# A change to a kernel

A Trainium2 kernel in Tile. Each change is traced through the code before it is run; then its result is given, and at the end why.

## The inputs

From the reference program:

~~~python
D_MODEL = 1024
BATCH = 1
SEQ = 1024
DEPTH = 1
HEAD_DIM = 64
N_HEADS = D_MODEL // HEAD_DIM
N_FOX_HEADS = N_HEADS // 2
N_SB_HEADS = N_HEADS - N_FOX_HEADS
FOX_WIDTH = N_FOX_HEADS * HEAD_DIM
SB_WIDTH = N_SB_HEADS * HEAD_DIM
MIX_WIDTH = FOX_WIDTH + SB_WIDTH
IN_COLS = 3 * FOX_WIDTH + N_FOX_HEADS + 3 * SB_WIDTH
D_FF = ((8 * D_MODEL // 3 + 127) // 128) * 128
CONV_WIDTH = 3
BLOCK_Q = 128
EPS = 1e-6
kernel_name = "hybrid_fox_stickbreaking_convffn"
_drawn_inputs = setup_inputs
def setup_inputs(seed: int = 0) -> dict:
    key = jax.random.key(seed)
    ks = jax.random.split(key, 13)
    f32 = jnp.float32
    x = jax.random.normal(ks[0], (BATCH, SEQ, D_MODEL), f32)
    attn_norm_g = 1.0 + 0.05 * jax.random.normal(ks[1], (DEPTH, D_MODEL), f32)
    w_in = jax.random.normal(ks[2], (DEPTH, D_MODEL, IN_COLS), f32) * D_MODEL ** -0.5
    forget_bias = (jnp.linspace(1.0, 6.0, N_FOX_HEADS, dtype=f32)[None, :]
                   + 0.1 * jax.random.normal(ks[3], (DEPTH, N_FOX_HEADS), f32))
    fox_out_g = 1.0 + 0.05 * jax.random.normal(ks[4], (DEPTH, FOX_WIDTH), f32)
    sb_out_g = 1.0 + 0.05 * jax.random.normal(ks[5], (DEPTH, SB_WIDTH), f32)
    w_out = jax.random.normal(ks[6], (DEPTH, MIX_WIDTH, D_MODEL), f32) * MIX_WIDTH ** -0.5
    ffn_norm_g = 1.0 + 0.05 * jax.random.normal(ks[7], (DEPTH, D_MODEL), f32)
    w_up = jax.random.normal(ks[8], (DEPTH, D_MODEL, 2 * D_FF), f32) * D_MODEL ** -0.5
    conv_w = jax.random.normal(ks[9], (DEPTH, CONV_WIDTH, 2 * D_FF), f32) * CONV_WIDTH ** -0.5
    conv_b = 0.02 * jax.random.normal(ks[10], (DEPTH, 2 * D_FF), f32)
    w_down = jax.random.normal(ks[11], (DEPTH, D_FF, D_MODEL), f32) * D_FF ** -0.5
    final_norm_g = 1.0 + 0.05 * jax.random.normal(ks[12], (D_MODEL,), f32)
    return {"x": x, "attn_norm_g": attn_norm_g, "w_in": w_in, "forget_bias": forget_bias,
            "fox_out_g": fox_out_g, "sb_out_g": sb_out_g, "w_out": w_out,
            "ffn_norm_g": ffn_norm_g, "w_up": w_up, "conv_w": conv_w, "conv_b": conv_b,
            "w_down": w_down, "final_norm_g": final_norm_g}
def setup_inputs(seed=0):
    import zlib
    import numpy as np
    out = dict(_drawn_inputs(seed))
    spreads = {}
    factors = {'conv_b': 5.135}
    for name, (base, spread) in spreads.items():
        noise = np.random.default_rng([zlib.crc32(name.encode()), seed]).standard_normal(out[name].shape)
        drawn = base * np.exp(spread * noise) if base else spread * noise
        out[name] = __import__('jax').numpy.asarray(drawn.astype(out[name].dtype))
    for name, factor in factors.items():
        out[name] = (out[name] * factor).astype(out[name].dtype)
    return out
~~~

## The kernel

This version passes the check below. Parts that the changes do not touch are left out, as marked.

~~~python
from contextlib import ExitStack
from functools import partial
import concourse.bass as bass
import concourse.tile as tile
from concourse import mybir
from concourse.masks import make_identity
from concourse._compat import with_exitstack
F32 = mybir.dt.float32
F32R = mybir.dt.float32r
BF16 = mybir.dt.bfloat16
AF = mybir.ActivationFunctionType
ALU = mybir.AluOpType
PSUM = bass.MemoryType.PSUM
DRAM = bass.MemoryType.DRAM
P = 128
D = 1024
T = 1024
KT = D // P
TB = T // P
NPAIR = 8
NFOX = 4
DFF = 2816
NJ = DFF // P
NPRE = 3
KN = (4, 3, 3)
NCH = len(KN)
PLAIN = 2 * sum(KN)
EPS = 1e-6
NEG = -1.0e30
SCALE = 0.125
CHUNKS = {
# ... lines 32 to 40 left out
C_GA, C_GO, C_GF, C_GL, C_CB, C_CW = 0, 8, 16, 24, 32, 32 + 2 * NJ
NCOL = 32 + 8 * NJ
PORD = ("a11", "s2", "a22", "a12", "s1", "s3", "s4")
PORD_D = ("a11", "a22", "s1", "s2", "a12", "s4", "s3")
ONTO = {"s2": "a11", "s4": "s1", "s3": "a11"}
LO_UP = ("s3", "s1")
LO_FIRST = ("a11", "a22", "a12")
ORDER, ORDER_LAST = (0, 1, 3, 2), (0, 1, 3, 2)
LAG, LEAD, RATE, PAUSE, TRC = 3, 40.0, 1.327, 12.0, 0.67
UA = 3
PARTS = ((0, 512), (512, 256), (768, 256))
NORM_AT = ((1, 3), (2, 3), (3, 0))
ROWS_AT = ((1, 6), (2, 6), (3, 1))
FINISH_AT = ((3, 0), (3, 1), (3, 3))
POOL_ROWS = (1, 3, 5, 7)
def f32(ap):
    return ap.bitcast(F32)
@with_exitstack
def layer(ctx, tc, xT, wqk, wv0, wv, wout, wup, wdn, cols, fbias, yT):
    nc = tc.nc
    act = nc.scalar.activation
    ctx.enter_context(tc.manual_schedule(engines={mybir.EngineType.SP}))
    const = ctx.enter_context(tc.tile_pool(name="const", bufs=1))
    dram = ctx.enter_context(tc.tile_pool(name="dram", bufs=1, space=DRAM))
    wraw = ctx.enter_context(tc.tile_pool(name="wraw", bufs=2, side="right"))
    wspl = ctx.enter_context(tc.tile_pool(name="wspl", bufs=3, side="right"))
    ident = const.tile([P, P], F32, name="ident")
    identb = const.tile([P, P], BF16, name="identb")
    ones = const.tile([P, 1], F32, name="ones")
    mask_f = const.tile([P, P], BF16, name="mask_f")
    mask_s = const.tile([P, P], BF16, name="mask_s")
    def constants():
        make_identity(nc, ident)
        nc.vector.tensor_copy(identb, ident)
        nc.vector.memset(ones, 1.0)
        maskw = stg.tile([P, P], F32, name="maskw", tag="full")
        nc.gpsimd.memset(maskw, 0.0)
        nc.gpsimd.affine_select(maskw, maskw, pattern=[[-1, P]], compare_op=ALU.is_ge,
                                fill=NEG, base=0, channel_multiplier=1)
        nc.vector.tensor_copy(mask_f, maskw)
        nc.gpsimd.affine_select(maskw, maskw, pattern=[[-1, P]], compare_op=ALU.is_ge,
                                fill=NEG, base=-1, channel_multiplier=1)
        nc.vector.tensor_copy(mask_s, maskw)
    warm = const.tile([P, 1], F32, name="warm")
    nc.vector.memset(warm, 0.0)
    act(warm, warm, AF.Square)
    col = const.tile([P, NCOL], F32, name="col")
    nc.scalar.dma_start(col, cols)
    fb = const.tile([P, 8], F32, name="fb")
    nc.scalar.dma_start(fb, fbias.to_broadcast([P, 8]))
    rst = const.tile([P, TB], F32, name="rst")
    rg = [const.tile([P, TB], F32, name=f"rg{g}") for g in range(2)]
    ss = [const.tile([P, TB], F32, name=f"ss{g}") for g in range(2)]
    def gcol(base, k):
        return col[:, base + k:base + k + 1]
    wq = []
    class W:
        def __init__(self, src, n, pieces=4, act=False):
            self.act = act
            self.src, self.n, self.pieces, self.done = src, n, pieces, 0
            self.raw = self.hi = self.lo = None
            self.pool, self.tag, self.own = wspl, "w", False
            self.index = len(wq)
            wq.append(self)
        def dma(self, a=0, b=None):
            if self.raw is None:
                self.raw = wraw.tile([P, 1056], F32, name="wraw")
            elif a == 0:
                return
            b = b or self.n
            nc.sync.dma_start(self.raw[:, a:b], self.src[:, a:b])
        def split(self, upto):
            if self.done == 0 and upto > 0:
                self.dma()
                self.hi = self.pool.tile([P, self.n if self.own else 1056], F32R, name=self.tag + "h")
                self.lo = self.pool.tile([P, self.n if self.own else 1056], F32R, name=self.tag + "l")
            while self.done < upto:
# ... lines 118 to 124 left out
                self.done += 1
        def get(self):
            self.split(self.pieces)
            return self.hi, self.lo
        def ahead(self, frac):
            for d in (1, 2):
                if self.index + d < len(wq):
                    n = wq[self.index + d]
                    n.dma()
                    if d == 1:
                        n.split(min(n.pieces, int(frac * n.pieces + 0.01)))
    def mm3(ps, ah, al, bh, bl, start, stop, more=False):
        nc.tensor.matmul(ps, ah, bh, start=start, stop=False, skip_group_check=more)
        nc.tensor.matmul(ps, ah, bl, start=False, stop=False, skip_group_check=more)
        nc.tensor.matmul(ps, al, bh, start=False, stop=stop, skip_group_check=more)
    small = ctx.enter_context(tc.tile_pool(name="small", bufs=4))
    def rsqrt_mean(out, ssum, n, width):
        v = small.tile([P, TB], F32, name="rs_v")[:, :n]
        s = small.tile([P, TB], F32, name="rs_s")[:, :n]
        nc.vector.tensor_scalar(v, ssum, 1.0 / width, EPS, ALU.mult, ALU.add)
        act(s, v, AF.Sqrt)
        nc.vector.reciprocal(s, s)
        t = small.tile([P, TB], F32, name="rs_t")[:, :n]
        nc.vector.tensor_tensor(t, s, s, ALU.mult)
        nc.vector.tensor_tensor(t, t, v, ALU.mult)
        nc.vector.tensor_scalar(t, t, -0.5, 1.5, ALU.mult, ALU.add)
        nc.vector.tensor_tensor(out, s, t, ALU.mult)
    def col_sums(ps, sq, ntb):
        for tb in range(ntb):
            nc.tensor.matmul(ps[:, tb:tb + 1], sq[:, tb * P:(tb + 1) * P], ones,
                             start=True, stop=True)
    def spread(ps, r, tb0, n):
        for j in range(n):
            nc.tensor.transpose(ps[:, j * P:(j + 1) * P],
                                r[:, tb0 + j:tb0 + j + 1].to_broadcast([P, P]), ident)
    def flat(ap):
        return ap.rearrange("p k c -> p (k c)")
    w_qk, w_v, w_o, w_up = {}, {}, {}, {}
    for p in range(NPAIR):
        if p and p % 2 == 0:
            for kh in range(2):
                w_v[p + kh] = W(flat(wv[p // 2 - 1, kh]), 1024)
# ... lines 167 to 178 left out
    ps_p = ctx.enter_context(tc.tile_pool(name="ps_p", bufs=2, space=PSUM))
    qkd = [dram.tile([2, P, T], F32, name=f"qkd{u}") for u in range(2 * NPAIR)]
    vd = [dram.tile([2, T, 2, P], F32, name=f"vd{j}") for j in range(NPAIR // 2)]
    od = [dram.tile([P, T], F32, name=f"od{p}") for p in range(NPAIR)]
    nfd = dram.tile([8, T], F32, name="nfd")
    x2d = [[dram.tile([P, 512], F32, name=f"x2d{m}_{c}") for c in range(2)] for m in range(KT)]
    x2f = [[dram.tile([P, 512], F32, name=f"x2f{m}_{c}") for c in range(2)] for m in range(KT)]
    td = [[dram.tile([P, 512], F32, name=f"td{p}_{i}") for i in range(7)] for p in range(NJ // 2)]
    xpool = ExitStack()
    xgp = xpool.enter_context(tc.tile_pool(name="xgp", bufs=1, side="right"))
    xh = [xgp.tile([P, T], F32R, name=f"xh{k}") for k in range(KT)]
    xl = [xgp.tile([P, T], F32R, name=f"xl{k}") for k in range(KT)]
    attn = ExitStack()
    stg = ctx.enter_context(tc.tile_pool(name="stg", bufs=2))
    rbc = const.tile([P, T], F32, name="rbc")
    qks = ExitStack()
    vsp = qks.enter_context(tc.tile_pool(name="vsp", bufs=3))
    def evac_qk(u, c, ps, pool=None):
        pool = pool or stg
        full = pool.tile([P, 512], F32, name="full")
        nc.vector.scalar_tensor_tensor(full, ps, SCALE if u % 2 == 0 else 1.0,
                                       rbc[:, c * 512:(c + 1) * 512], op0=ALU.mult, op1=ALU.mult)
        hl = pool.tile([P, 2, 512], F32R, name="hl")
        nc.scalar.copy(hl[:, 0, :], full)
        eng = nc.gpsimd if pool is stg else nc.vector
        eng.tensor_tensor(hl[:, 1, :], full, f32(hl[:, 0, :]), ALU.subtract)
        nc.sync.dma_start(qkd[u][:, :, c * 512:(c + 1) * 512].rearrange("h p t -> p h t"), f32(hl))
    def wslice(t, k, n=P):
        return t[:, k * n:(k + 1) * n]
    def qk_unit(u):
        w = w_qk[u]
        box = {}
        def step(c, k):
            if k == 0:
                box[c] = ps_p.tile([P, 512], F32, name="pj")
            wh, wl = w.get()
            sl = slice(c * 512, (c + 1) * 512)
            mm3(box[c], wslice(wh, k), wslice(wl, k), xh[k][:, sl], xl[k][:, sl],
                k == 0, k == KT - 1)
            w.ahead((c * KT + k + 1) / (2 * KT))
            if k == KT - 1:
                evac_qk(u, c, box[c])
# ... lines 221 to 223 left out
    yf = const.tile([P, TB, 8], F32, name="yf")
    def v_quarter(j):
        n = 264 if j == 0 else 256
        box = {}
        def step(tb, k0):
            if k0 == 0:
                box[tb] = ps_p.tile([P, 512], F32, name="pj")
            ps = box[tb]
            sl = slice(tb * P, (tb + 1) * P)
            for k in range(k0, k0 + 2):
                wh, wl = w_v[2 * j + k // 4].get()
                h = wslice(wh, k % 4, n)
                l = wslice(wl, k % 4, n)
                nc.tensor.matmul(ps[:, :n], xh[k][:, sl], h, start=(k == 0), stop=False)
                nc.tensor.matmul(ps[:, :n], xh[k][:, sl], l, start=False, stop=False)
                nc.tensor.matmul(ps[:, :n], xl[k][:, sl], h, start=False, stop=(k == KT - 1))
            if tb > 0:
                w_v[2 * j + 1].ahead((tb * KT + k0 + 2 - KT) / (TB * KT - KT))
            if k0 < KT - 2:
                return
            vs = vsp.tile([P, 2, 4, 64], F32R, name="vs")
# ... lines 245 to 258 left out
    def forget_gate():
        def t(name):
            return small.tile([P, TB * 8], F32, name=name, bufs=1)
# ... lines 262 to 274 left out
    def forget_scan(pool, nm):
        l = fgt["l"]
        nf = stg.tile([8, T], F32, name="nf", tag="hl")
        for c2 in range(2):
            ps = pool.tile([P, 512], F32, name=nm)
# ... lines 280 to 282 left out
            lt = stg.tile([8, 512], F32, name="lt", tag="full")
# ... lines 284 to 287 left out
    with tc.tile_pool(name="ps_0", bufs=6, space=PSUM) as ps0, \
            tc.tile_pool(name="st0", bufs=4) as st0:
        sqa = st0.tile([P, T], F32, name="sqa", bufs=1)
        psq = {}
        xr = []
        for k in range(KT):
            xr.append(st0.tile([P, T], F32, name=f"xr{k}", bufs=1))
# ... lines 295 to 303 left out
        for k in range(KT):
# ... lines 305 to 312 left out
            else:
                sq = st0.tile([P, T], F32, name="sq", bufs=2)
# ... lines 315 to 319 left out
        for k in range(KT):
            if k == KT - 1:
                pss = ps0.tile([P, 512], F32, name="p0")
                col_sums(pss, sqa, TB)
                rsqrt_mean(rst, pss[:, :TB], TB, D)
            for u in range(2):
                wh, wl = w_qk[u].get()
                for c in range(2):
                    if k == 0:
                        psq[u, c] = ps0.tile([P, 512], F32, name="p0")
# ... lines 330 to 334 left out
        for c in range(2):
            pb = ps0.tile([P, 512], F32, name="p0")
# ... lines 337 to 341 left out
    fp = qks.enter_context(tc.tile_pool(name="fp", bufs=2))
    qkp = qks.enter_context(tc.tile_pool(name="qkp", bufs=2))
    vp = qks.enter_context(tc.tile_pool(name="vp", bufs=2))
    bcp = attn.enter_context(tc.tile_pool(name="bcp", bufs=1))
    ptp = attn.enter_context(tc.tile_pool(name="ptp", bufs=2))
    pp = attn.enter_context(tc.tile_pool(name="pp", bufs=4))
    op = attn.enter_context(tc.tile_pool(name="op", bufs=1))
    ps_s = attn.enter_context(tc.tile_pool(name="ps_s", bufs=3, space=PSUM))
    ps_t = attn.enter_context(tc.tile_pool(name="ps_t", bufs=2, space=PSUM))
    ps_o = attn.enter_context(tc.tile_pool(name="ps_o", bufs=1, space=PSUM))
    NQ = 2
    oacc = bcp.tile([P, T], F32, name="oacc")
    qi = []
    ptl = [[bcp.tile([P, 512], F32R, name=f"pt{n}{i}") for n in "hl"] for i in range(2)]
# ... lines 356 to 362 left out
    def defer(n, f):
        pend.append([n, f])
    def tick():
        run = []
        for e in pend:
            e[0] -= 1
            if e[0] < 0:
                run.append(e)
        for e in run:
            pend.remove(e)
            e[1]()
    def load_head(p, hb):
        while fill["ready"] < p:
            step_fill()
        h0 = hb * 64
        q = qkp.tile([P, T], F32R, name="q")
        kh = qkp.tile([P, T], F32R, name="kh")
        kl = qkp.tile([P, T], F32R, name="kl")
        nc.sync.dma_start(f32(q), qkd[2 * p][:, h0:h0 + 64, :])
        for s, t in enumerate((kh, kl)):
            for r in (0, 64):
                nc.sync.dma_start(f32(t[r:r + 64]), qkd[2 * p + 1][s, h0:h0 + 64, :])
        heads[p, hb] = [q, kh, kl, None, None]
    def load_v(p, hb):
        vt = vp.tile([P, TB, P], F32R, name="vt")
        nc.sync.dma_start(f32(vt), vd[p // 2][p % 2, :, hb, :].rearrange("(b t) c -> t b c", t=P))
        heads[p, hb][3] = vt
        if p < NFOX:
            fbt = fp.tile([P, T + 1], F32, name="fbt")[:, :T]
            hd = 2 * p + hb
            nc.sync.dma_start(fbt, nfd[hd:hd + 1, :].to_broadcast([P, T]))
            heads[p, hb][4] = fbt
        if hb == 0:
            heads["o", p] = op.tile([P, T], F32, name="ot")
    def score(p, hb, i, ws):
# ... lines 398 to 400 left out
        w = pp.tile([P, T], F32, name="w")
        ws[i] = w
        m = None
        if not fox:
            if len(qi) < NQ:
                qi.append(fp.tile([P, T + 1], F32, name="fbt"))
# ... lines 407 to 409 left out
        for c0, cn in CHUNKS[i]:
            s = ps_s.tile([P, 512], F32, name="s")
            qb = q[:, i * P:(i + 1) * P]
            diag = c0 <= i * P < c0 + cn
            nc.tensor.matmul(s[:, :cn], qb, kh[:, c0:c0 + cn], start=True, stop=False)
            nc.tensor.matmul(s[:, :cn], qb, kl[:, c0:c0 + cn], start=False, stop=not diag)
            if diag:
                o = i * P - c0
                nc.tensor.matmul(s[:, o:o + P], identb, mask_f if fox else mask_s,
                                 start=False, stop=True)
            un = min(cn, n - c0)
            if fox:
                m2 = small.tile([P, 1], F32, name="m")
                nc.vector.tensor_tensor_reduce(
                    out=w[:, c0:c0 + un], in0=s[:, :un], in1=fbt[:, c0:c0 + un], scale=-1.0,
                    scalar=3.0e38 if m is None else m, op0=ALU.add, op1=ALU.min, accum_out=m2)
                m = m2
            else:
                act(qt[:, T - n + c0:T - n + c0 + un], s[:, :un], AF.Sigmoid, scale=-1.0)
                act(w[:, c0:c0 + un], s[:, :un], AF.Sigmoid)
        if fox:
            l = small.tile([P, 1], F32, name="l")
            act(w[:, :n], w[:, :n], AF.Exp, scale=-1.0, bias=m, accum_out=l)
            def rest():
                nc.vector.reciprocal(l, l)
                nc.gpsimd.tensor_scalar(w[:, :n], w[:, :n], l, 1.0, ALU.mult, ALU.mult)
        else:
            def rest():
                rev = slice(T - 1, T - n - 1 if n < T else None, -1)
                nc.vector.tensor_tensor_scan(qt[:, rev], qt[:, rev], qt[:, rev], 1.0, ALU.mult, ALU.bypass)
                nc.gpsimd.tensor_tensor(w[:, :n], w[:, :n], qt[:, T - n + 1:T + 1], ALU.mult)
        defer(0, rest)
    def trans(g, mm, ws, box):
        last = mm == g
        z = P if last else 0
        tp = ps_t.tile([P, 512], F32, name="tp")
        for a, kb in enumerate((2 * mm + 1, 2 * mm)):
            for b in range(2):
                if kb > 2 * g + b:
                    continue
                nc.tensor.transpose(tp[:, a * 256 + b * P:a * 256 + (b + 1) * P],
                                    ws[2 * g + b][:, kb * P:(kb + 1) * P], ident)
        if last:
            ph, pl = ptl[count[1] % 2]
            count[1] += 1
        else:
            ph = ptp.tile([P, 512], F32R, name="ph")
            pl = ptp.tile([P, 512], F32R, name="pl")
# ... lines 458 to 460 left out
    def pv(p, hb, g, mm, box):
        vt = heads[p, hb][3]
        if mm == 0:
            box["o"] = ps_o.tile([P, 256], F32, name="o")
        o = box["o"]
        ph, pl = box[mm]
        for a, kb in enumerate((2 * mm + 1, 2 * mm)):
            sl = slice(a * 256, (a + 1) * 256)
            nc.tensor.matmul(o, vt[:, kb, :], ph[:, sl], start=(mm == 0 and a == 0), stop=False)
            nc.tensor.matmul(o, vt[:, kb, :], pl[:, sl], start=False, stop=(mm == g and a == 1))
        if mm == g:
            h0 = hb * 64
            r, r2 = slice(h0, h0 + 64), slice(64 - h0, 128 - h0)
            ot = heads["o", p]
            def fold():
                tm = op.tile([P, 256], F32, name="tm")
                nc.vector.tensor_copy(tm[r], o[r2])
                nc.vector.tensor_tensor(ot[r, g * 256:(g + 1) * 256], o[r], tm[r], ALU.add)
            defer(0, fold)
    def finish(p):
        ot = heads["o", p]
        g = 0 if p < NFOX else 1
        def go():
# ... lines 484 to 490 left out
            sq = pp.tile([P, T], F32, name="osq", tag="w")
# ... lines 492 to 495 left out
            if p == NFOX - 1:
                defer(12, partial(sums, oacc, ps_p, "pj"))
            elif p == NPAIR - 1:
                fill["sums"] = partial(sums, oacc)
        def sums(sq, pool, nm):
            pss = pool.tile([P, 512], F32, name=nm)
            col_sums(pss, sq, TB)
            rsqrt_mean(rg[g], pss[:, :TB], TB, D // 2)
        defer(0, go)
    def attention_stream():
        hs = [(p, hb) for p in range(NPAIR) for hb in range(2)]
        prev = []
        yield 0, partial(load_v, 0, 0)
        for n, (p, hb) in enumerate(hs):
            ws = {}
            order = ORDER_LAST if n == len(hs) - 1 else ORDER
            for gi, g in enumerate(order):
                if gi == 1 and n + 1 < len(hs):
                    yield 0, partial(load_head, *hs[n + 1])
                    yield 0, partial(load_v, *hs[n + 1])
# ... lines 516 to 523 left out
                for mm in range(g + 1):
                    prev.append(pvs[mm])
                    prev += tr[mm + LAG:mm + LAG + 1]
                if n == len(hs) - 1:
                    if gi == 1:
                        prev += [(0, partial(load_og, 4)), (0, partial(load_og, 5))]
# ... lines 530 to 536 left out
    def group_spread(g, dst, pool, nm):
        for c in range(2):
            pb = pool.tile([P, 512], F32, name=nm)
            spread(pb, rg[g], 4 * c, 4)
            nc.scalar.copy(dst[:, c * 512:(c + 1) * 512], pb)
    def load_og(p, last=False):
        if p == NPAIR - 1:
            raw = heads["o", p]
        else:
            raw = stg.tile([P, T], F32, name="oraw", tag="hl")
            nc.sync.dma_start(raw, od[p])
        pool = fill["ogp"] if p < NFOX else fill["ogs"]
        hi = pool.tile([P, T], F32R, name=f"ogh{p}")
        lo = pool.tile([P, T], F32R, name=f"ogl{p}")
        act(hi, raw, AF.Copy, scale=gcol(C_GO, p))
        nc.vector.scalar_tensor_tensor(lo, raw, gcol(C_GO, p), f32(hi), op0=ALU.mult, op1=ALU.subtract)
        fill["og"][p] = (hi, lo)
    def open_out():
        xpool.close()
        fill["ogs"] = osx.enter_context(tc.tile_pool(name="ogs", bufs=1, side="right"))
        fill["ogp"] = ogf.enter_context(tc.tile_pool(name="ogp", bufs=1, side="right"))
        group_spread(0, rbc, ps_p, "pj")
        fill["og"] = {}
        for p in range(4):
            load_og(p)
    def out_step(part, m, c, k, ps):
        og = fill["og"]
        sl = slice(c * 512, (c + 1) * 512)
        w = w_o[part, m // 2]
        wh, wl = w.get()
        kk = (m % 2) * 4 + k
        oh, ol = og[k if part == 0 else 4 + k]
        mm3(ps, wslice(wh, kk), wslice(wl, kk), oh[:, sl], ol[:, sl], k == 0, k == 3)
        return w, sl
    def fox_out():
        box = {}
        def step(m, c, k):
            if c == 0 and k == 0:
                box["x"] = stg.tile([P, T], F32, name="xin", tag="hl")
                nc.sync.dma_start(box["x"], xT[m * P:(m + 1) * P, :])
            if k == 0:
                box["p"] = ps_p.tile([P, 512], F32, name="pj")
            w, sl = out_step(0, m, c, k, box["p"])
            w.ahead(((m % 2) * 8 + c * 4 + k + 1) / 16)
            if k == 3:
                t = stg.tile([P, 512], F32, name="t1", tag="full")
# ... lines 583 to 589 left out
    def fill_stream():
        yield from v_quarter(0)
        yield 0, forget_gate
        for p in range(1, NPAIR):
# ... lines 594 to 596 left out
            if p == 1:
                yield 0, partial(forget_scan, ps_p, "pj")
            yield from qk_unit(2 * p + 1)
            yield 0, partial(fill.__setitem__, "ready", p)
        yield 0, open_out
        yield PAUSE, lambda: None
        yield from fox_out()
    fs = fill_stream()
    tf = ta = 0.0
    def step_fill():
        nonlocal tf
        nxt = next(fs, None)
        if nxt is None:
            return False
        tf += nxt[0]
        nxt[1]()
        return True
    def fill_to(t):
        while tf < t and step_fill():
            pass
    fill_to(10.0)
# ... lines 618 to 627 left out
    for m in range(2):
        box[m] = ps_p.tile([P, 512], F32, name="pj")
    for k in range(4):
        out_step(1, 0, 0, k, box[0])
    w_o[1, 0].ahead(0.5)
    fill["sums"](ps_t, "tp")
    for k in range(4):
        out_step(1, 1, 0, k, box[1])
    w_o[1, 0].ahead(1.0)
    group_spread(1, rbc, ps_s, "s")
    attn.close()
    qks.close()
    ogf.close()
    x2x = ExitStack()
    b1p = ctx.enter_context(tc.tile_pool(name="b1p", bufs=1))
    sp_ = ctx.enter_context(tc.tile_pool(name="sp_", bufs=1))
    x2p = x2x.enter_context(tc.tile_pool(name="x2p", bufs=1))
    ps_u = ctx.enter_context(tc.tile_pool(name="ps_u", bufs=6, space=PSUM))
    def halves(pool, name):
        return [[pool.tile([P, 512], F32R, name=f"{name}{n}{k}") for n in "hl"] for k in range(4)]
    b11, b21 = halves(b1p, "b11"), halves(b1p, "b21")
    x2 = {}
    def load_x2(m, c):
        x2[m, c] = x2p.tile([P, 512], F32, name=f"x2_{m}_{c}")
        nc.sync.dma_start(x2[m, c], x2d[m][c])
    for m in range(4):
        load_x2(m, 0)
    turn = [0]
    def bank():
        turn[0] += 1
        if (turn[0] - 1) % 8 < 6:
            return ps_u.tile([P, 512], F32, name="u")
        return ps_p.tile([P, 512], F32, name="pj")
    def norm_cols(sqs, n):
        pn = bank()
        for tb in range(n):
            for i, sq in enumerate(sqs):
                nc.tensor.matmul(pn[:, tb:tb + 1], sq[:, tb * P:(tb + 1) * P], ones,
                                 start=(i == 0), stop=(i == len(sqs) - 1))
        rr = small.tile([P, TB], F32, name="rr")
        rsqrt_mean(rr[:, :n], pn[:, :n], n, D)
        return rr
    def norm_rows(rr, n, dst):
        pb = bank()
        spread(pb, rr, 0, n)
        nc.scalar.copy(dst, pb[:, :n * P])
    def split(dst, src, eng=None):
        nc.scalar.copy(dst[0], src)
        (eng or nc.vector).tensor_tensor(dst[1], src, f32(dst[0]), ALU.subtract)
    def normed(k, c):
        t = x2[k, c]
        nc.vector.scalar_tensor_tensor(t, t, gcol(C_GF, k), rbc[:, c * 512:(c + 1) * 512],
                                       op0=ALU.mult, op1=ALU.mult)
        return t
    sqs = {}
    for c in range(2):
        sl = slice(c * 512, (c + 1) * 512)
        for m in range(KT):
            if (m, c) not in x2:
                load_x2(m, c)
            if c == 0:
                if m + 4 < KT and (m + 4, 0) not in x2:
                    load_x2(m + 4, 0)
                if m >= 4:
                    for q in (2 * m - 8, 2 * m - 7):
                        load_x2(q, 1)
            if c == 0 and m < 2:
                ps = box[m]
            else:
                ps = bank()
                for k in range(4):
                    w, _ = out_step(1 + c, m, c, k, ps)
                    w.ahead(((m % 2) * 4 + k + 1) / 8)
            t = stg.tile([P, 512], F32, name="t1", tag="full")
# ... lines 702 to 704 left out
            if m == 0:
                if c == 1:
                    rr = norm_cols(sqs[0], 4)
                sqa = x2p.tile([P, 512], F32, name="sqa")
                act(sqa, x2[m, c], AF.Square)
            else:
                sq = stg.tile([P, 512], F32, name="sq", tag="hl")
                act(sq, x2[m, c], AF.Square)
                if m < KT - 1:
                    nc.gpsimd.tensor_tensor(sqa, sqa, sq, ALU.add)
                else:
                    sqs[c] = (sqa, sq)
            if c == 1:
                if m == 1:
                    norm_rows(rr, 4, rbc[:, :512])
                elif m > 1:
                    for k in (m - 2,) if m < 6 else (2 * m - 8, 2 * m - 7):
                        f = normed(k, 0)
                        split(b11[k] if k < 4 else b21[k - 4], f)
    osx.close()
    tp_ = ctx.enter_context(tc.tile_pool(name="tblk", bufs=1, side="right"))
    t2, t4, t1, t3, b22 = (halves(tp_, n) for n in ("t2", "t4", "t1", "t3", "b22"))
    def product(w, o, b, n=4, onto=None):
        ps = onto or bank()
        wh, wl = w
        for k in range(n):
            sl = slice(o + k * P, o + (k + 1) * P)
            mm3(ps, wh[:, sl], wl[:, sl], b[k][0], b[k][1], k == 0 and onto is None, k == n - 1,
                onto is not None)
        return ps
    steps = [("u", j, 4) for j in range(NJ)] + [(c, mp, KN[c]) for c in range(NCH) for mp in range(KT // 2)]
    NS = len(steps)
    st = [dict() for _ in steps]
    def first(j):
        w = w_up[j]
        st[j]["m1"] = product(w.get(), 0, b11)
        w.ahead(0.5)
    def second(j):
        w = w_up[j]
        st[j]["m2"] = product(w.get(), 512, b21)
        w.ahead(1.0)
    first(0)
    rr = norm_cols(sqs[1], 4)
    for q in (3, 7):
        act(x2[q, 1], x2[q, 1], AF.Copy, scale=gcol(C_GF, q))
    norm_rows(rr, 4, rbc[:, 512:])
    first(1)
    first(2)
    stream = [(j, n) for j in range(NS) for n in (PORD if j < NJ else PORD_D)
              if j >= NPRE or n not in ("a11", "a12")]
    made, tiles, plain = {}, {}, {}
    pos = [0]
    def weights(j, half):
        c, i, kn = steps[j]
        if c == "u":
            return flat(wup[2 * i + half])
        o = (sum(KN[:c]) * KT + (2 * i + half) * kn) * 2 * P * P
        return wdn[o:o + 2 * kn * P * P].rearrange("(p c) -> p c", p=P)
    def raws(j):
        if j < NS and "g" not in st[j]:
            for n, half in (("v", 1), ("g", 0)):
                t = wraw.tile([P, 1056], F32, name="wraw")[:, :2 * P * steps[j][2]]
                st[j][n] = t
                nc.sync.dma_start(t, weights(j, half))
        if j == NS:
            for q in range(2):
                plain[q] = wraw.tile([P, 1056], F32, name="wraw")
                o = (PLAIN * KT + 8 * q) * P * P
                nc.sync.dma_start(plain[q][:, :1024],
                                  wdn[o:o + 8 * P * P].rearrange("(p c) -> p c", p=P))
    def sums(j):
        d = st[j]
        w = steps[j][2] * P
        g, v = d["g"], d["v"]
        for n in ("s1", "s2", "s3"):
            d[n] = sp_.tile([P, 512], F32, name=n)[:, :w]
        d["s4"] = d["s2"]
        nc.gpsimd.tensor_tensor(d["s1"], v[:, :w], v[:, w:], ALU.add)
        nc.gpsimd.tensor_tensor(d["s2"], d["s1"], g[:, :w], ALU.subtract)
    def sums2(j):
        d = st[j]
        w = steps[j][2] * P
        g, v = d["g"], d["v"]
        nc.gpsimd.tensor_tensor(d["s3"], g[:, :w], v[:, :w], ALU.subtract)
        nc.gpsimd.tensor_tensor(d["s4"], g[:, w:], d["s2"], ALU.subtract)
    def pair_tile():
        return wspl.tile([P, 1056], F32R, name="wh"), wspl.tile([P, 1056], F32R, name="wl")
    def produce(i):
        j, n = stream[i]
        if i % 2 == 0:
            tiles[i // 2] = pair_tile()
        h, l = tiles[i // 2]
        w = steps[j][2] * P
        o = (i % 2) * 512
        raws(j)
        d = st[j]
        if n[0] == "s" and "s1" not in d:
            sums(j)
        src = {"a11": lambda: d["g"][:, :w], "a12": lambda: d["g"][:, w:],
               "a22": lambda: d["v"][:, w:]}.get(n, lambda: d[n])()
        nc.scalar.copy(h[:, o:o + w], src)
        eng = nc.vector if j > NJ or n in (LO_UP if j < NJ else LO_FIRST) else nc.gpsimd
        eng.tensor_tensor(l[:, o:o + w], src, f32(h[:, o:o + w]), ALU.subtract)
        made[j, n] = ((h, l), o)
        if n == "s2":
            sums2(j)
        if n == ("a12" if j >= NPRE else "a22"):
            raws(j + 1)
    def plain_split(q):
        h, l = pair_tile()
        for o in (0, 512):
            sl = slice(o, o + 512)
            nc.scalar.copy(h[:, sl], plain[q][:, sl])
            (nc.vector if o else nc.gpsimd).tensor_tensor(l[:, sl], plain[q][:, sl], f32(h[:, sl]), ALU.subtract)
        plain[q] = (h, l)
    def ahead_to(i):
        while pos[0] < min(i + 1, len(stream)):
            produce(pos[0])
            pos[0] += 1
    hold, m1, ua = {}, {}, {}
    second(0)
    second(1)
    second(2)
    for j in range(2):
        hold[j] = stg.tile([P, T], F32, name="hold", tag="hl")
        nc.scalar.copy(hold[j][:, :512], st[j]["m1"])
    def hi(dst, src):
        nc.scalar.copy(dst[0], src)
    def lo(dst, src):
        nc.vector.tensor_tensor(dst[1], src, f32(dst[0]), ALU.subtract)
    def c11(j):
        nc.vector.tensor_tensor(hold[j][:, 512:], st[j]["m2"], hold[j][:, :512], ALU.add)
    x4 = {}
    for k in range(4):
# ... lines 839 to 847 left out
        if k == 2:
            x4[k] = x2p.tile([P, 512], F32, name="sqa")
        else:
            x4[k] = stg.tile([P, 512], F32, name="t2f", tag="full")
# ... lines 852 to 880 left out
    upp = up.enter_context(tc.tile_pool(name="upp", bufs=1))
    for j in range(NPRE):
        m1[j] = upp.tile([P, 512], F32, name="m1s", bufs=UA)
        ua[j] = upp.tile([P, T], F32, name="ua", bufs=UA)
# ... lines 885 to 890 left out
    def conv(t, u, us):
        cw = C_CW + 3 * u
        act(t, us, AF.Identity, scale=col[:, cw + 2:cw + 3], bias=gcol(C_CB, u))
        for s, tap in ((1, 1), (2, 0)):
            nc.vector.scalar_tensor_tensor(t[:, s:], us[:, :T - s], col[:, cw + tap:cw + tap + 1],
                                           t[:, s:], op0=ALU.mult, op1=ALU.add)
    idx = 0
    bmat = {"a11": b11, "s2": t2, "a22": t4, "s1": t1, "s3": t3, "a12": b21, "s4": b22}
    kind = {n: i for i, n in enumerate(PORD)}
    tt = nc.vector.tensor_tensor
    buf = {"n": 0}
    def stage(upphase):
        i = buf["n"] % 6
        buf["n"] += 1
        if upphase:
            if i in (0, 1):
                if i == 0:
                    buf["ua"] = upp.tile([P, T], F32, name="ua", bufs=UA)
                return buf["ua"][:, i * 512:(i + 1) * 512]
            if i in (3, 5):
                return upp.tile([P, 512], F32, name="m1s", bufs=UA)
        elif i % 3:
            if i % 3 == 1:
                buf["hl"] = stg.tile([P, T], F32, name="hl", tag="hl")
            return buf["hl"][:, (i % 3 - 1) * 512:(i % 3) * 512]
        return stg.tile([P, 512], F32, name="ffr", tag="full")
    def operand(dst, src, upphase, eng=None):
        raw = stage(upphase)
        nc.sync.dma_start(raw, src)
        split(dst, raw, eng)
    def operands(n, c, upphase):
        for i in range(KN[c]):
            operand(bmat[n][i], td[sum(KN[:c]) + i][kind[n]], upphase,
                    nc.gpsimd if i == 0 else None)
    def save(p, n, t):
        nc.sync.dma_start(td[p][kind[n]], t)
    def combine(p, fe, fo):
        b11_, b12_, b21_, b22_ = fe[:, :512], fe[:, 512:], fo[:, :512], fo[:, 512:]
        save(p, "a11", b11_)
        save(p, "a12", b21_)
        save(p, "s4", b22_)
        x1 = stg.tile([P, 512], F32, name="x1", tag="full")
        tt(x1, b12_, b11_, ALU.subtract)
        save(p, "s1", x1)
        x2_ = stg.tile([P, 512], F32, name="x2", tag="full")
# ... lines 936 to 939 left out
        x4 = stg.tile([P, 512], F32, name="x4", tag="full")
        tt(x4, x2_, b21_, ALU.subtract)
        save(p, "a22", x4)
    prev = None
    for j in range(NJ):
        d = st[j]
        for n in PORD:
            if j < NPRE and n in ("a11", "a12"):
                continue
            ahead_to(idx + 4)
            w, o = made[j, n]
            idx += 1
            ps = product(w, o, bmat[n])
            if n == "a11":
                m1[j] = upp.tile([P, 512], F32, name="m1s", bufs=UA)
                nc.scalar.copy(m1[j], ps)
            elif n == "s2":
                u2 = upp.tile([P, 512], F32, name="u2")
                tt(u2, ps, m1[j], ALU.add)
            elif n == "a22":
                m4 = ps
            elif n == "s1":
                u4 = upp.tile([P, 512], F32, name="u4")
                tt(u4, ps, u2, ALU.add)
                m5 = ps
            elif n == "s3":
                u3 = upp.tile([P, 512], F32, name="u3")
                ub = upp.tile([P, T], F32, name="ub")
# ... lines 968 to 970 left out
            elif n == "a12":
                ua[j] = upp.tile([P, T], F32, name="ua", bufs=UA)
                tt(ua[j][:, :512], ps, m1[j], ALU.add)
            elif n == "s4":
                tt(ua[j][:, 512:], ps, u4, ALU.add)
            if j == NJ - 1:
                operands(n, 0, True)
        tv = upp.tile([P, T], F32, name="tv")
        conv(tv, 2 * j + 1, ub)
        tg = stg.tile([P, T], F32, name="tg", tag="hl")
# ... lines 981 to 983 left out
        if j % 2 == 0:
            prev = tg
        elif j < PLAIN:
            combine(j // 2, prev, tg)
        if j >= PLAIN and j < NJ - 1:
            for c in range(2):
                nc.sync.dma_start(td[j // 2][2 * (j % 2) + c], tg[:, c * 512:(c + 1) * 512])
    up.close()
    buf["n"] = 0
    fin = ctx.enter_context(tc.tile_pool(name="fin", bufs=1))
    y = {}
    for m in range(KT):
        for c in range(2):
            y[m, c] = fin.tile([P, 512], F32, name=f"y{m}_{c}")
    def load_y(mp):
        for m in (2 * mp, 2 * mp + 1):
            for c in range(2):
                nc.sync.dma_start(y[m, c], x2f[m][c])
        if mp == 1:
            for c in range(2):
                nc.sync.dma_start(td[-1][2 + c], tg[:, c * 512:(c + 1) * 512])
    spare = [t[n] for n in range(KN[1], 4) for t in (b11, t2, t4, b21, t1, t3)]
    rest = {}
    for s in range(NJ, NS):
        c, mp, kn = steps[s]
        ev, od_ = 2 * mp, 2 * mp + 1
        on = {}
        for n in PORD_D:
            ahead_to(idx + 4)
            if s == NS - 1 and n == PORD_D[3]:
                plain_split(0)
            if s == NS - 1 and n == PORD_D[-1]:
                plain_split(1)
            w, o = made[s, n]
            idx += 1
            ps = on[n] = product(w, o, bmat[n], kn, on.get(ONTO.get(n)))
            if c == 0 and n == PORD_D[0]:
                if mp == 0:
                    load_y(0)
                elif mp < KT // 2 - 1:
                    load_y(mp + 1)
            if c == 0 and mp == 0 and n == PORD_D[3]:
                load_y(1)
            if n in ("a11", "a12"):
                tt(y[ev, 0], ps, y[ev, 0], ALU.add)
            elif n == "a22":
                tt(y[od_, 0], y[od_, 0], ps, ALU.subtract)
            elif n in ("s2", "s4"):
                tt(y[ev, 1], ps, y[ev, 1], ALU.add)
            else:
                tt(y[od_, 1], ps, y[od_, 1], ALU.add)
                if n == "s3":
                    tt(y[od_, 0], ps, y[od_, 0], ALU.add)
            if mp == KT // 2 - 1 and c < NCH - 1:
                operands(n, c + 1, False)
            if c == 1 and mp == 1 and kind[n] < 4:
                i = kind[n]
                rest[i // 2, i % 2] = spare[i]
                operand(spare[i], td[-1][i], False)
    sqp, rrs = {}, {}
    def norm_part(i):
        rrs[i] = norm_cols(sqp[i], PARTS[i][1] // P)
    def rows_part(i):
        norm_rows(rrs[i], PARTS[i][1] // P, rbc[:, PARTS[i][0]:sum(PARTS[i])])
    def finish_part(i):
        t0, tn = PARTS[i]
        rb = rbc[:, t0:t0 + tn]
        h, o = t0 // 512, t0 % 512
        for m in range(KT):
            t = y[m, h][:, o:o + tn]
            if m in POOL_ROWS:
                nc.gpsimd.tensor_tensor(t, t, rb, ALU.mult)
            else:
                nc.vector.scalar_tensor_tensor(t, t, gcol(C_GL, m), rb, op0=ALU.mult, op1=ALU.mult)
            eng = nc.scalar if i == len(PARTS) - 1 and m % 2 == 0 else nc.sync
            eng.dma_start(yT[m * P:(m + 1) * P, t0:t0 + tn], t)
    def events(i, m):
        for places, f in ((NORM_AT, norm_part), (ROWS_AT, rows_part), (FINISH_AT, finish_part)):
            for q, at in enumerate(places):
                if at == (i, m):
                    f(q)
    for i, (t0, tn) in enumerate(PARTS):
        h, o = t0 // 512, t0 % 512
        sqa = sp_.tile([P, 512], F32, name=f"s{i % 2 + 1}")[:, :tn]
        for m in range(KT):
            events(i, m)
            ps = bank()[:, :tn]
            wh, wl = plain[m // 4]
            for r in range(2):
# ... lines 1073 to 1077 left out
            sq = stg.tile([P, T], F32, name="sq", tag="hl")[:, :tn]
# ... lines 1079 to 1084 left out
    for m in range(4):
        events(len(PARTS), m)
_INS = ["xT", "wqk", "wv0", "wv", "wout", "wup", "wdn", "cols", "fbias"]
_OUTS = [((D, T), "float32")]
def _layout(x, attn_norm_g, w_in, forget_bias, fox_out_g, sb_out_g, w_out,
            ffn_norm_g, w_up, conv_w, conv_b, w_down, final_norm_g):
    import numpy as np
    w_in, w_out, w_up, w_down = (np.asarray(a)[0] for a in (w_in, w_out, w_up, w_down))
    sb = 3 * 512 + 8
    def unit(w, c0, n=P, k0=0, kn=KT):
        return w[k0 * P:(k0 + kn) * P, c0:c0 + n].reshape(kn, P, n).transpose(1, 0, 2)
    wqk = []
    for p in range(NPAIR):
        b = p * P if p < NFOX else sb + (p - NFOX) * P
        wqk += [unit(w_in, b), unit(w_in, b + 512)]
    vc = [1024, 1280, sb + 1024, sb + 1280]
    wf = np.concatenate([w_in[:, 1024:1280], w_in[:, 1536:1544]], axis=1)
    wv0 = np.stack([unit(wf, 0, 264, 4 * kh, 4) for kh in range(2)])
    wv = np.stack([np.stack([unit(w_in, vc[j], 256, 4 * kh, 4) for kh in range(2)]) for j in (1, 2, 3)])
    wo = w_out.reshape(2, 4, P, 4, 2, P).transpose(0, 3, 2, 4, 1, 5).reshape(2, 4, P, 1024)
    wup = []
    for j in range(NJ):
        wup += [unit(w_up, j * P), unit(w_up, DFF + j * P)]
    wd = w_down.reshape(NJ, P, KT, P)
    wdn, k0 = [], 0
    for kn in KN:
        q = wd[k0:k0 + 2 * kn].reshape(kn, 2, P, KT, P).transpose(3, 2, 1, 0, 4)
        wdn.append(q.reshape(-1))
        k0 += 2 * kn
    wdn.append(wd[PLAIN:].reshape(2, P, 2, 4, P).transpose(2, 1, 3, 0, 4).reshape(-1))
    def cols(v):
        return np.asarray(v).reshape(-1, P).T
    def gv(v):
        return np.asarray(v).reshape(2, NJ, P).transpose(2, 1, 0)
    cw = np.stack([gv(conv_w[0][t]) for t in range(3)], axis=-1)
    c = np.concatenate([cols(attn_norm_g[0]), cols(fox_out_g[0]), cols(sb_out_g[0]),
                        cols(ffn_norm_g[0]), cols(final_norm_g),
                        gv(conv_b[0]).reshape(P, -1), cw.reshape(P, -1)], axis=1)
    return {"xT": np.asarray(x)[0].T, "wqk": np.stack(wqk), "wv0": wv0, "wv": wv, "wout": wo,
            "wup": np.stack(wup), "wdn": np.concatenate(wdn), "cols": c,
            "fbias": np.asarray(forget_bias)}
def kernel(**inputs):
    import numpy as _np
    import concourse.bacc as _bacc
    import concourse.tile as _tile
    from concourse import mybir as _mybir
    from concourse.bass_utils import run_bass_kernel_spmd as _run
    laid = _layout(**{k: _np.asarray(v) for k, v in inputs.items()})
    nc = _bacc.Bacc("TRN2", target_bir_lowering=False, num_devices=1)
    arrays, args = {}, []
    for name in _INS:
        a = _np.ascontiguousarray(laid[name])
        arrays[f"in_{name}_dram"] = a
        args.append(nc.dram_tensor(f"in_{name}_dram", a.shape, _mybir.dt.from_np(a.dtype), kind="ExternalInput").ap())
    for i, (shape, dtype) in enumerate(_OUTS):
        dt = _mybir.dt.from_np(_np.dtype(dtype))
        args.append(nc.dram_tensor(f"out_{i}_dram", shape, dt, kind="ExternalOutput").ap())
    with _tile.TileContext(nc) as tc:
        layer(tc, *args)
    r = _run(nc, [arrays], core_ids=[0])
    y = r.results[0]["out_0_dram"]
    return _np.ascontiguousarray(_np.asarray(y).T)[None]
~~~

## The check

Each version is built for the chip and then run in the instruction-level simulator with its race detector on. The run must end, and the outputs must be finite and agree with the reference within bounds. A version can fail by a data race, a semaphore race, a deadlock, NaN or inf, wrong values, a read of memory that it has not written, or a refusal by the build. The simulator fills memory that was never written with NaN and refuses most reads of bytes that still belong to an earlier tile. Tile gives a tile its slot at its first write; tiles of one tag take their slots in the order in which the code first writes them, while other ready work may be reordered; a deadlock over slots is found when the kernel is built.

## Change 1, to the kernel above

~~~diff
--- before.py
+++ after.py
@@ -62,7 +62,7 @@
     ctx.enter_context(tc.manual_schedule(engines={mybir.EngineType.SP}))
     const = ctx.enter_context(tc.tile_pool(name="const", bufs=1))
     dram = ctx.enter_context(tc.tile_pool(name="dram", bufs=1, space=DRAM))
-    wraw = ctx.enter_context(tc.tile_pool(name="wraw", bufs=2, side="right"))
+    wraw = ctx.enter_context(tc.tile_pool(name="wraw", bufs=4, side="right"))
     wspl = ctx.enter_context(tc.tile_pool(name="wspl", bufs=3, side="right"))
     ident = const.tile([P, P], F32, name="ident")
     identb = const.tile([P, P], BF16, name="identb")
@@ -640,7 +640,7 @@
     ogf.close()
     x2x = ExitStack()
     b1p = ctx.enter_context(tc.tile_pool(name="b1p", bufs=1))
-    sp_ = ctx.enter_context(tc.tile_pool(name="sp_", bufs=1))
+    sp_ = ctx.enter_context(tc.tile_pool(name="sp_", bufs=2))
     x2p = x2x.enter_context(tc.tile_pool(name="x2p", bufs=1))
     ps_u = ctx.enter_context(tc.tile_pool(name="ps_u", bufs=6, space=PSUM))
     def halves(pool, name):
@@ -724,8 +724,8 @@
     osx.close()
     tp_ = ctx.enter_context(tc.tile_pool(name="tblk", bufs=1, side="right"))
     t2, t4, t1, t3, b22 = (halves(tp_, n) for n in ("t2", "t4", "t1", "t3", "b22"))
-    def product(w, o, b, n=4, onto=None):
-        ps = onto or bank()
+    def product(w, o, b, n=4, onto=None, pool=None):
+        ps = onto or (pool.tile([P, 512], F32, name="u" if pool is ps_u else "pj") if pool else bank())
         wh, wl = w
         for k in range(n):
             sl = slice(o + k * P, o + (k + 1) * P)
@@ -750,8 +750,16 @@
     norm_rows(rr, 4, rbc[:, 512:])
     first(1)
     first(2)
-    stream = [(j, n) for j in range(NS) for n in (PORD if j < NJ else PORD_D)
+    units = [(j,) for j in range(NJ)] + [(j, j + 1) for j in range(NJ, NS, 2)]
+    stream = [(j, n) for q in units for n in (PORD if q[0] < NJ else PORD_D) for j in q
               if j >= NPRE or n not in ("a11", "a12")]
+    follow = {}
+    for q, r in zip(units, units[1:] + [(NS,)]):
+        if len(q) == len(r):
+            follow.update({j: (i,) for j, i in zip(q, r)})
+        else:
+            follow.update({j: () for j in q})
+            follow[q[-1]] = r
     made, tiles, plain = {}, {}, {}
     pos = [0]
     def weights(j, half):
@@ -809,7 +817,8 @@
         if n == "s2":
             sums2(j)
         if n == ("a12" if j >= NPRE else "a22"):
-            raws(j + 1)
+            for q in follow[j]:
+                raws(q)
     def plain_split(q):
         h, l = pair_tile()
         for o in (0, 512):
@@ -1004,26 +1013,22 @@
                 nc.sync.dma_start(td[-1][2 + c], tg[:, c * 512:(c + 1) * 512])
     spare = [t[n] for n in range(KN[1], 4) for t in (b11, t2, t4, b21, t1, t3)]
     rest = {}
-    for s in range(NJ, NS):
-        c, mp, kn = steps[s]
-        ev, od_ = 2 * mp, 2 * mp + 1
+    for unit in units[NJ:]:
+        c, _, kn = steps[unit[0]]
+        last = steps[unit[-1]][1] == KT // 2 - 1
         on = {}
-        for n in PORD_D:
+        for at, (n, s) in enumerate((n, s) for n in PORD_D for s in unit):
+            mp = steps[s][1]
+            ev, od_ = 2 * mp, 2 * mp + 1
             ahead_to(idx + 4)
-            if s == NS - 1 and n == PORD_D[3]:
-                plain_split(0)
-            if s == NS - 1 and n == PORD_D[-1]:
-                plain_split(1)
+            if s >= NS - 2 and at in (10, 12):
+                plain_split(at // 2 - 5)
             w, o = made[s, n]
             idx += 1
-            ps = on[n] = product(w, o, bmat[n], kn, on.get(ONTO.get(n)))
-            if c == 0 and n == PORD_D[0]:
-                if mp == 0:
-                    load_y(0)
-                elif mp < KT // 2 - 1:
-                    load_y(mp + 1)
-            if c == 0 and mp == 0 and n == PORD_D[3]:
-                load_y(1)
+            ps = on[s, n] = product(w, o, bmat[n], kn, on.get((s, ONTO.get(n))),
+                                    pool=ps_p if n in ("a22", "a12") else ps_u)
+            if c == 0 and unit[0] == NJ and at in (0, 2, 6, 10):
+                load_y(at // 3)
             if n in ("a11", "a12"):
                 tt(y[ev, 0], ps, y[ev, 0], ALU.add)
             elif n == "a22":
@@ -1034,9 +1039,11 @@
                 tt(y[od_, 1], ps, y[od_, 1], ALU.add)
                 if n == "s3":
                     tt(y[od_, 0], ps, y[od_, 0], ALU.add)
-            if mp == KT // 2 - 1 and c < NCH - 1:
+            if s != unit[-1]:
+                continue
+            if last and c < NCH - 1:
                 operands(n, c + 1, False)
-            if c == 1 and mp == 1 and kind[n] < 4:
+            if c == 1 and not last and kind[n] < 4:
                 i = kind[n]
                 rest[i // 2, i % 2] = spare[i]
                 operand(spare[i], td[-1][i], False)
@@ -1130,7 +1137,8 @@
     from concourse import mybir as _mybir
     from concourse.bass_utils import run_bass_kernel_spmd as _run
     laid = _layout(**{k: _np.asarray(v) for k, v in inputs.items()})
-    nc = _bacc.Bacc("TRN2", target_bir_lowering=False, num_devices=1)
+    nc = _bacc.Bacc("TRN2", target_bir_lowering=False, num_devices=1,
+                    dynamic_dma_scratch_size=1024)
     arrays, args = {}, []
     for name in _INS:
         a = _np.ascontiguousarray(laid[name])
~~~

### Trace

1. The diff, hunk by hunk.
 - `wraw` goes from 2 to 4 slots of 1056 fp32.
 - `sp_` goes from 1 to 2 slots for each of the tags s1, s2 and s3.
 - `product` gains `pool`: `ps_u` (tag u, 6 banks) or `ps_p` (tag pj, 2 banks).
 - `units` pairs the down steps 22..33. `stream` is reordered inside each pair, and `follow` names which raws to load next.
 - `produce` calls `raws(q)` for `q in follow[j]`.
 - The down loop runs over pairs. It changes the `plain_split` and `load_y` triggers, the keys of `on`, the PSUM pool choice, and the conditions on `operands` and `spare`.
 - `Bacc` gets `dynamic_dma_scratch_size=1024`.

2. Space. `wraw` adds 2 * 4224 = 8448 bytes per partition and `sp_` adds 3 * 2048 = 6144, together 14592. The Trainium skill's SBUF page puts the descriptor scratch at 16 KiB per partition; a scratch of 1024 bytes would free 15360. The net is 768 bytes less than before, where both pools are open. The scratch serves DMAs issued from GpSimd. Every printed `dma_start` is on `nc.sync` or `nc.scalar`, including `eng = nc.scalar if ... else nc.sync`, so no printed line needs it. The left-out lines are not judged.

3. `follow`. `NJ` = 22 and `NS` = 22 + 3*4 = 34, so the pairs are (22,23), (24,25) ... (32,33). For j < 21, `follow[j] = (j+1,)`. At (21,) against (22,23) the lengths differ, so `follow[21] = (22, 23)`. Then `follow[22] = (24,)` and `follow[23] = (25,)`. At the end, `follow[32] = ()` and `follow[33] = (34,)`, so `raws(34)` loads `plain` once. Every key exists.

4. `wraw` slots. Is a raw overwritten while still wanted? In PORD_D the readers of g and v are a11, a22, `sums` at s1, `sums2` at s2, and a12. Then s4 and s3 read only `d[...]`. `raws(24)` is issued after a12 of 22 and takes slots of this unit's raws whose readers (those of v22 and g22, and of v23 up to `sums2(23)`) all stand earlier in the code. At step 21 four tiles are asked for; v22 and g22 take step 20's slots, and v23 and g23 take step 21's. In PORD the readers of step 21's raws are also all placed by a12. This closes, with no slot wait on later code.

5. `sp_`. `sums(22)` and `sums(23)` hold both slots. `sums(24)` is reached at s1 of 24, after s3 of 22 in the stream, which was the last reader of 22's tiles. The in-place s4 over s2 is written by `sums2` after the s2 copy and its subtraction. Closed.

6. Stream against consumption. The stream runs `for n ... for j in q`, and the loop runs `for n in PORD_D for s in unit`: the same order. `idx` starts the down phase at 154 - 6 = 148, and the stream has 232 entries. With `ahead_to(idx + 4)`, tile pairs k..k+2 are live, which fits three `wspl` slots. In the last unit (first idx 218), at = 10 is idx 228 and at = 12 is idx 230. `plain_split(0)` makes pair 116 in the slot of 113 (226, 227), already multiplied. `plain_split(1)` makes pair 117 in the slot of 114 (228, 229), also already multiplied. `raws(34)` comes from stream entry 227, produced at idx 223, so `plain` exists by then. Closed.

7. PSUM. Per unit, a11 and s1 take 4 banks of `ps_u`; s2, s3 and s4 add onto them. a22 and a12 take 4 turns over the 2 banks of `ps_p`. The next unit's a11 pair takes the two remaining u banks, and its s1 pair reuses banks of the previous unit, whose last reads (the s4 and s3 additions) are earlier in the code. `on.get((s, ONTO.get(n)))` is None for a11, a22, s1 and a12. The two steps of a pair never share a bank, so no start flag clears the other's partial sum.

8. `operands`. `last` holds for the pair with mp 2 and 3, and `if s != unit[-1]: continue` places the reload of `bmat[n]` after both products that read it. `spare` takes index 3 of each block, which c = 1 (`kn` = 3) does not read. Closed for the destinations; the source `td[-1]` follows in step 10.

9. `load_y`. The line is `if c == 0 and unit[0] == NJ and at in (0, 2, 6, 10): load_y(at // 3)`. By hand:
 - at = 0 (a11, s = 22): 0 // 3 = 0, `load_y(0)`.
 - at = 1 (a11, s = 23): no load.
 - at = 2 (a22, s = 22): 2 // 3 = 0, `load_y(0)` again.
 - at = 6 (s2, s = 22): `load_y(2)`.
 - at = 10 (s4, s = 22): `load_y(3)`.
 `load_y(1)` is never called. Who else writes `y[2, c]` and `y[3, c]`? They are created by `fin.tile`, and the only initial write is the DMA from `x2f` inside `load_y`. At at = 1, `mp` = 1 and `ev` = 2, so `tt(y[ev, 0], ps, y[ev, 0], ALU.add)` reads `y[2, 0]` with no write before it. This occurs on every schedule, in the second product of the down phase. `fin` opens after `up.close()`, so those bytes are either never written or an earlier tile's.

10. Consequences of the same line. `if mp == 1:` in `load_y` holds the only DMA of `tg` into `td[-1][2 + c]`, since the up loop's store needs `j < NJ - 1`. So `td[-1][2]` and `td[-1][3]` are never written, yet `operand(spare[i], td[-1][i], False)` reads them for i = 2 and 3 in the first unit of c = 1. The second `load_y(0)` also reloads `y[0, 0]` after a11 of step 22 was added to it, which drops that product. That would be wrong values, but it is met behind the unwritten read.

11. Could the at = 1 read be served by a later load? No: no at value yields 1, since at // 3 = 1 needs at in 3..5 and none is in the tuple. Even a load there would come after the addition at at = 1.

12. Weighing. Space, raw slots, split pairs and PSUM rotation close. The certain fault is the missing `load_y(1)`: `y[2, 0]` is read by the addition of a11 of step 23 before anything writes it. The unwritten `td[-1][2..3]` is met later, and the doubled `load_y(0)` is a value fault behind both. The forecast is a read of unwritten or stale tile memory; NaN from the same bytes is the next likeliest label.

Verdict before the run: it reads memory that it has not written, or goes out of bounds (chance of passing: 2 in 100).

### Result

The version read memory that it had not written, or went out of bounds.

~~~text
RuntimeError: Attempt to read data for sbuf tensor y2_0_11277 (id: 1584) accessed memory that's potentially conflicting with
  - ua_11244 (line 917, id: 1575)
~~~

## Trying a fix

Step 9 found it: `load_y(at // 3)` never calls `load_y(1)`, so the addition at at = 1 reads y2_0 over the old bytes of `ua`. The repair needs indices 0 to 3 once each, with 1 by at = 1, which also cures step 10's two faults.

~~~diff
--- before.py
+++ after.py
@@ -1028,6 +1028,6 @@
             ps = on[s, n] = product(w, o, bmat[n], kn, on.get((s, ONTO.get(n))),
                                     pool=ps_p if n in ("a22", "a12") else ps_u)
-            if c == 0 and unit[0] == NJ and at in (0, 2, 6, 10):
-                load_y(at // 3)
+            if c == 0 and unit[0] == NJ and at in (0, 1, 6, 10):
+                load_y((0, 1, 6, 10).index(at))
             if n in ("a11", "a12"):
                 tt(y[ev, 0], ps, y[ev, 0], ALU.add)
~~~

The calls become `load_y(0)`, `load_y(1)`, `load_y(2)` and `load_y(3)`, once each and each before its first addition. The `tg` stores now precede the first new hl tile of the down phase and every read of `td[-1]`. No space is added; the sync queue waits there for work of step 21. The raw, split and PSUM rotations recount cleanly, so a fault in a left-out line or in the smaller scratch is the remaining risk. Chance of passing: 88 in 100.

The patched version passed the check.

The run confirms that loads 0 to 3, once each, close the fault, and that no later fault stops the run in the simulator; the patched version was not run on a chip. The patch cures the missing load and keeps the pairing, pools and scratch size. It moves the second call from `at` = 2 to `at` = 1 and makes it `load_y(1)`; `load_y(1)` could also stand at `at` = 0. The smaller scratch was not tested alone.

## Why change 1 failed

The deciding rule is the checker's: most reads of bytes that still belong to an earlier tile are refused, this addition's among them. The missing write follows from the code. Before the change, `load_y(1)` had its own line at `PORD_D[3]` of step 22, ahead of every product of step 23. A chip would be harmed too (not run): the code would add products to leftover bytes in place of `x2f`.

The trace in hindsight. Step 9 decided it: the four values of `at // 3` worked by hand, then the reader at `at` = 1 set against the only initial writer. Recounted: the sums 8448, 6144 and 14592 against 15360, `idx` 148 and 232 entries, split pairs 113 to 117, and the bank turns all hold. The two later faults of step 10 were never reached in a run, but follow from the code. The pass of the patched version agrees with the closings on space, raw slots, split pairs and PSUM rotation in the simulator; step 2 had set aside the left-out lines for scratch use.

To carry over. When a loop is regrouped and its load triggers become arithmetic on a counter, evaluate that arithmetic for every trigger value, check that each load index occurs exactly once, and place each load before the first read of its tiles; check also side work tied to one index, such as the store under `if mp == 1:`.
